# A change to a kernel

A Trainium2 kernel in Tile. Each change is traced through the code before it is run; then its result is given, and at the end why.

## The inputs

From the reference program:

~~~python
D_MODEL = 2048
BATCH = 1
SEQ = 512
DEPTH = 1
CHUNK = 64
N_MIXERS = 4
CONV_KERNEL = 31
LN_EPS = 1e-5
RWKV_HEAD_DIM = 64
RWKV_HEADS = D_MODEL // RWKV_HEAD_DIM
DECAY_LORA = 96
AAA_LORA = 96
GATE_LORA = 256
GN_EPS = 64e-5
SHORT_KERNEL = 3
FOX_HEAD_DIM = 128
FOX_HEADS = D_MODEL // FOX_HEAD_DIM
Q_BLOCK = 128
D_FF = 4 * D_MODEL
RMS_EPS = 1e-6
kernel_name = "hybrid_conformer_rwkv7_shortconv_fox_trunk"
_drawn_inputs = setup_inputs
def setup_inputs(seed: int = 0) -> dict:
    key = jax.random.key(seed)
    ks = iter(jax.random.split(key, 48))
    D = D_MODEL
    nA, nB, nC, nD = (_n_layers_of(m) for m in range(N_MIXERS))
    H, N = RWKV_HEADS, RWKV_HEAD_DIM
    def nrm(shape, scale):
        return jax.random.normal(next(ks), shape, jnp.float32) * scale
    def gain(shape):
        return 1.0 + nrm(shape, 0.02)
    inp = {}
    inp["x"] = nrm((BATCH, SEQ, D), 1.0)
    inp["norm1_g"] = gain((DEPTH, D))
    inp["norm2_g"] = gain((DEPTH, D))
    inp["mlp_w1"] = nrm((DEPTH, D, D_FF), D ** -0.5)
    inp["mlp_w2"] = nrm((DEPTH, D_FF, D), D_FF ** -0.5)
    inp["cc_w_in"] = nrm((nA, D, 2 * D), D ** -0.5)
    inp["cc_b_in"] = nrm((nA, 2 * D), 0.02)
    inp["cc_dw"] = nrm((nA, CONV_KERNEL, D), CONV_KERNEL ** -0.5)
    inp["cc_dw_b"] = nrm((nA, D), 0.02)
    inp["cc_ln_g"] = gain((nA, D))
    inp["cc_ln_b"] = nrm((nA, D), 0.02)
    inp["cc_w_out"] = nrm((nA, D, D), D ** -0.5)
    inp["cc_b_out"] = nrm((nA, D), 0.02)
    inp["rw_mu"] = jax.random.uniform(next(ks), (nB, 6, D), jnp.float32)
    inp["rw_w_rkv"] = nrm((nB, 3, D, D), D ** -0.5)
    inp["rw_w0"] = jax.random.uniform(next(ks), (nB, D), jnp.float32, -6.0, -1.0)
    inp["rw_w1"] = nrm((nB, D, DECAY_LORA), D ** -0.5)
    inp["rw_w2"] = nrm((nB, DECAY_LORA, D), 0.5 * DECAY_LORA ** -0.5)
    inp["rw_a0"] = nrm((nB, D), 0.02)
    inp["rw_a1"] = nrm((nB, D, AAA_LORA), D ** -0.5)
    inp["rw_a2"] = nrm((nB, AAA_LORA, D), AAA_LORA ** -0.5)
    inp["rw_g1"] = nrm((nB, D, GATE_LORA), D ** -0.5)
    inp["rw_g2"] = nrm((nB, GATE_LORA, D), GATE_LORA ** -0.5)
    inp["rw_k_k"] = 0.85 + nrm((nB, D), 0.1)
    inp["rw_k_a"] = 1.0 + nrm((nB, D), 0.1)
    inp["rw_r_k"] = nrm((nB, H, N), 0.1)
    inp["rw_gn_g"] = gain((nB, D))
    inp["rw_gn_b"] = nrm((nB, D), 0.02)
    inp["rw_w_o"] = nrm((nB, D, D), D ** -0.5)
    inp["sc_w_in"] = nrm((nC, D, 3 * D), D ** -0.5)
    inp["sc_conv_w"] = nrm((nC, SHORT_KERNEL, D), SHORT_KERNEL ** -0.5)
    inp["sc_w_out"] = nrm((nC, D, D), D ** -0.5)
    w_qkv = nrm((nD, D, 3 * D), D ** -0.5)
    w_f = nrm((nD, D, FOX_HEADS), 0.1 * D ** -0.5)
    inp["fx_w_qkvf"] = jnp.concatenate([w_qkv, w_f], axis=-1)
    inp["fx_b_f"] = jax.random.uniform(next(ks), (nD, FOX_HEADS), jnp.float32, 1.0, 5.0)
    inp["fx_w_o"] = nrm((nD, D, D), D ** -0.5)
    inp["final_g"] = gain((D,))
    return inp
def setup_inputs(seed=0):
    import zlib
    import numpy as np
    out = dict(_drawn_inputs(seed))
    spreads = {}
    factors = {'norm1_g': 4.382,
     'norm2_g': 3.318,
     'cc_b_in': 4.415,
     'cc_ln_g': 4.163,
     'cc_ln_b': 5.001,
     'cc_b_out': 3.082,
     'final_g': 8.082,
     'cc_dw_b': 6.826}
    for name, (base, spread) in spreads.items():
        noise = np.random.default_rng([zlib.crc32(name.encode()), seed]).standard_normal(out[name].shape)
        drawn = base * np.exp(spread * noise) if base else spread * noise
        out[name] = __import__('jax').numpy.asarray(drawn.astype(out[name].dtype))
    for name, factor in factors.items():
        out[name] = (out[name] * factor).astype(out[name].dtype)
    return out
~~~

## The kernel

This version passes the check below. Parts that the changes do not touch are left out, as marked.

~~~python
from contextlib import ExitStack
import numpy as np
import concourse.bacc as bacc
import concourse.bass as bass
import concourse.tile as tile
from concourse import mybir
from concourse._compat import with_exitstack
from concourse.bass_utils import run_bass_kernel_spmd
from concourse.masks import make_identity
F32 = mybir.dt.float32
F32R = mybir.dt.float32r
AF = mybir.ActivationFunctionType
ALU = mybir.AluOpType
PSUM = bass.MemoryType.PSUM
P = 128
T = 512
D = 2048
FF = 8192
NT = D // P
NTOK = T // P
KC = 31
LN_EPS = 1e-5
RMS_EPS = 1e-6
GROUP = 8
NG = FF // P // GROUP
POOL_TAPS = 6
LAST_POOL = 8
PE_TAPS = (12, 10)
ACT_TAPS = (7, 3)
GATE_A = 15
GATE_B = 5
B_STEPS = (3, 2)
B_ACT = (1, 1)
B_PE = (4, 5)
B_SUMS = (2, 11, 13, 14)
B_DONE = 11
B_FROM = (6, 2)
C_EMIT = (3, 4, 8, 9)
AHEAD_OUT = (7, 9, 10, 11)
FIRST_POOL = 7
ADD_X = "ggvgvgggggvgggvg"
SQ_X = "avaavaavaavaavaa"
LO_W0 = "vvvvgvgg"
LO_A = "ggggvvgggvvvgvgg"
LO_B = "gvgvgvgvgvgvgvgv"
LO_C = "vvvg"
BLOCKS = ("11", "12", "21", "22")
LOADS = {"P1": ("11",), "P2": ("21",), "P3": (), "P4": (), "P5": ("12",), "P6": ("22",), "P7": ()}
ORDER = [("P1", 0), ("P5", 0), ("P2", 0), ("P1", 1), ("P5", 1), ("P6", 0), ("P6", 1), ("P3", 0), ("P3", 1), ("P7", 0),
         ("P7", 1), ("P2", 1), ("P4", 0), ("P4", 1)]
LEFT = {"P1": 0, "P4": 1, "P2": 2, "P5": 3, "P6": 4, "P7": 5, "P3": 6}
BANK = {"P1": "X", "P6": "X", "P7": "X", "P4": "X", "P5": "Y", "P3": "Y", "P2": "Z"}
READS = {"P1": "11", "P6": "12", "P7": "22", "P4": "21", "P5": "22", "P3": "12", "P2": "11"}
OPENS = ("P1", "P5", "P2")
V_G1, V_G2, V_BV, V_BG, V_DWB, V_LNG, V_LNB, V_BOUT = (16 * i for i in range(8))
V_DW = 128
V_END = V_DW + KC * NT
HT = T // 2
@with_exitstack
def trunk(ctx: ExitStack, tc: tile.TileContext, xT, vec, fg, w_in, w_out, w1, w2s, w2a, w2b, out):
    nc = tc.nc
    const = ctx.enter_context(tc.tile_pool(name="const", bufs=1))
    big = ctx.enter_context(tc.tile_pool(name="big", bufs=16))
    wts = ctx.enter_context(tc.tile_pool(name="wts", bufs=4))
    tmp = ctx.enter_context(tc.tile_pool(name="tmp", bufs=2))
    front = ExitStack()
    early = front.enter_context(tc.tile_pool(name="early", bufs=1))
    psm = ctx.enter_context(tc.tile_pool(name="psm", bufs=6, space=PSUM))
    psx = ctx.enter_context(tc.tile_pool(name="psx", bufs=2, space=PSUM))
    def bank(tag="mm"):
        return (psm if tag == "mm" else psx).tile([P, 512], F32, tag=tag, name=tag)
    def engine(letter):
        return nc.vector if letter == "v" else nc.gpsimd
    class Plain:
        def __init__(self, src, eng):
            self.src, self.eng = src, eng
        def load(self):
            pass
        def make(self, hi, lo, cut=None):
            raw = wts.tile([P, 1024], F32, tag="raw", name="raw", bufs=4)
            for sl in (slice(0, cut), slice(cut, 1024)) if cut else (slice(0, 1024),):
                nc.sync.dma_start(out=raw[:, sl], in_=self.src[:, sl])
                nc.scalar.copy(out=hi[:, sl], in_=raw[:, sl])
                (nc.vector if sl.stop == cut else self.eng).tensor_tensor(out=lo[:, sl], in0=raw[:, sl], in1=hi[:, sl].bitcast(F32), op=ALU.subtract)
    class Sums:
        def __init__(self, src):
            self.src = src
            self.raw = {}
        def get(self, b, hs):
            if (b, hs) not in self.raw:
                pool, tag = (wts, "raw") if b[1] == "2" else (mlp[0], "rb")
                t = pool.tile([P, 1024], F32, tag=tag, name=f"b{b}", bufs=4)
                nc.sync.dma_start(out=t, in_=self.src[BLOCKS.index(b), hs])
                self.raw[b, hs] = t
            return self.raw[b, hs]
    class Factor:
        def __init__(self, sums, product, hs):
            self.sums, self.product, self.hs = sums, product, hs
        def load(self):
            for b in LOADS[self.product]:
                self.sums.get(b, self.hs)
        def make(self, hi, lo):
            b11, b12, b21, b22 = (self.sums.raw.get((b, self.hs)) for b in BLOCKS)
            sub = ALU.subtract
            if self.product == "P1":
                s = b11
            elif self.product == "P2":
                s = b21
            elif self.product == "P3":
                s = b22
            elif self.product == "P5":
                s = b11
                nc.gpsimd.tensor_tensor(out=s, in0=b12, in1=b11, op=sub)
            elif self.product == "P6":
                s = b11
                nc.gpsimd.tensor_tensor(out=s, in0=b22, in1=b11, op=sub)
            elif self.product == "P7":
                s = b12
                nc.gpsimd.tensor_tensor(out=s, in0=b22, in1=b12, op=sub)
            else:
                s = b11
                nc.gpsimd.tensor_tensor(out=s, in0=b21, in1=b11, op=sub)
            nc.scalar.copy(out=hi, in_=s)
            for sl in (slice(0, 512), slice(512, 1024)):
# ... lines 125 to 127 left out
    class Stream:
        AHEAD = 4
        LOAD = 2
        def __init__(self, items):
            self.items = items
            self.made = []
        def emit(self, cut=None):
            i = len(self.made)
            for x in self.items[i : i + self.LOAD + 1]:
                x.load()
            hi = wts.tile([P, 1024], F32R, tag="wh", name="wh")
            lo = wts.tile([P, 1024], F32R, tag="wl", name="wl")
            self.items[i].make(hi, lo, **({"cut": cut} if cut else {}))
            self.made.append((hi, lo))
        def get(self, i):
            while len(self.made) < min(i + 1 + self.AHEAD, len(self.items)):
                self.emit()
            return self.made[i]
    items = []
    for j in range(NT):
        items += [Plain(w_in[j, c], engine(LO_W0[4 * j + c]) if j < 2 else nc.gpsimd) for c in range(4)]
    for q in range(4):
        items += [Plain(w_out[q, c], nc.gpsimd) for c in range(0 if q else 4, 8)]
    for g in range(NG):
        items += [Plain(w1[g * GROUP + f, c], nc.gpsimd if c else nc.vector) for f in range(GROUP) for c in range(2)]
        if g < NG - 1:
            for q in range(2):
                sums = Sums(w2s[g, q])
                items += [Factor(sums, *x) for x in ORDER]
        else:
            items += [Plain(w2a[n, c], nc.gpsimd if c % 2 else nc.vector) for n in range(4) for c in range(2)]
    stream = Stream(items)
    cursor = [0]
    mlp = [None]
    def chunk():
        got = stream.get(cursor[0])
        cursor[0] += 1
        return got
    v = early.tile([P, V_END], F32, name="v")
    nc.scalar.dma_start(out=v[:, :V_DW], in_=vec[:, :V_DW])
    def col(base, j):
        return v[:, base + j : base + j + 1]
    ident = early.tile([P, P], F32, name="ident")
    ones = early.tile([P, P], F32, name="ones")
    nc.vector.memset(ones, 1.0)
    mean1 = early.tile([P, P], F32, name="mean1")
    nc.vector.memset(mean1, 1.0 / P)
    eps_rms = const.tile([P, 1], F32, name="eps_rms")
    nc.vector.memset(eps_rms, RMS_EPS)
    root0 = const.tile([P, 1], F32, name="root0")
    nc.scalar.activation(out=root0, in_=eps_rms, func=AF.Sqrt)
    NU = 3
    us = [early.tile([P, KC - 1 + T], F32, name=f"u{i}") for i in range(NU)]
    for u in us:
        nc.vector.memset(u[:, : KC - 1], 0.0)
    def inv_sqrt(var, eps_tile, eps, n):
        s = tmp.tile([P, n], F32, tag="st", name="s", bufs=12)
        nc.scalar.activation(out=s, in_=var, func=AF.Sqrt, bias=eps_tile, scale=1.0)
        y = tmp.tile([P, n], F32, tag="st", name="y", bufs=12)
        nc.vector.reciprocal(out=y, in_=s)
        ve = tmp.tile([P, n], F32, tag="st", name="ve", bufs=12)
        nc.vector.tensor_scalar(out=ve, in0=var, scalar1=eps, scalar2=-0.5, op0=ALU.add, op1=ALU.mult)
        yy = tmp.tile([P, n], F32, tag="st", name="yy", bufs=12)
        nc.vector.tensor_tensor(out=yy, in0=y, in1=y, op=ALU.mult)
        nc.vector.tensor_tensor(out=yy, in0=yy, in1=ve, op=ALU.mult)
        r = tmp.tile([P, n], F32, tag="st", name="r", bufs=12)
        nc.vector.scalar_tensor_tensor(out=r, in0=yy, scalar=1.5, in1=y, op0=ALU.add, op1=ALU.mult)
        return r
    def col_sums(dst, acc):
        for b in range(NTOK):
            nc.tensor.matmul(out=dst[:, b : b + 1], lhsT=acc[:, b * P : (b + 1) * P], rhs=ones[:, 0:1], start=True, stop=True)
    def spread(cols):
        ps = bank("ax")
        for b in range(NTOK):
            nc.tensor.matmul(out=ps[:, b * P : (b + 1) * P], lhsT=cols[:, b : b + 1].broadcast_to([P, P]), rhs=ident, start=True, stop=True)
        return ps
    def split_scaled(src, g, name):
        hi = big.tile([P, T], F32R, tag="hh", name=f"{name}h")
        lo = big.tile([P, T], F32R, tag="hl", name=f"{name}l")
        nc.scalar.activation(out=hi, in_=src, func=AF.Copy, scale=g)
        nc.vector.scalar_tensor_tensor(out=lo, in0=src, scalar=g, in1=hi.bitcast(F32), op0=ALU.mult, op1=ALU.subtract)
        return hi, lo
    def mm3(ps, w, x, first, last, **how):
        (wh, wl), (xh, xl) = w, x
        nc.tensor.matmul(out=ps, lhsT=wh, rhs=xh, start=first, stop=False, **how)
        nc.tensor.matmul(out=ps, lhsT=wh, rhs=xl, start=False, stop=False, **how)
        nc.tensor.matmul(out=ps, lhsT=wl, rhs=xh, start=False, stop=last, **how)
    acc1 = early.tile([P, T], F32, name="acc1")
    acc2 = early.tile([P, T], F32, name="acc2")
    shift = const.tile([P, T], F32, name="shift")
    xt = [early.tile([P, T], F32, tag="xa", bufs=16, name=f"xt{k}") for k in range(NT)]
    h = [None] * NT
    pvg = [None] * NT
    def in_chunk(j, c):
        if c == 0:
            pvg[j] = (bank(), bank())
        w = chunk()
        for i in range(4):
            in_tile(j, 4 * c + i, w)
    def in_tile(j, k, w):
        wh, wl = w
        for o, ps in zip((0, P), pvg[j]):
            sl = slice(k % 4 * 2 * P + o, k % 4 * 2 * P + o + P)
            mm3(ps, (wh[:, sl], wl[:, sl]), h[k], k == 0, k == NT - 1)
    gated = {}
    def gate(j):
        pv, pg = pvg[j]
        tg = early.tile([P, T], F32, tag="t", name="tg", bufs=4)
        nc.vector.tensor_tensor(out=tg, in0=row1, in1=pg, op=ALU.mult)
        tv = early.tile([P, T], F32, tag="t", name="tv", bufs=4)
        nc.vector.tensor_tensor(out=tv, in0=row1, in1=pv, op=ALU.mult)
        sig = early.tile([P, T], F32, tag="t", name="sig", bufs=4)
        nc.scalar.activation(out=sig, in_=tg, func=AF.Sigmoid, bias=col(V_BG, j))
        gated[j] = (tv, sig)
    def glu(j):
        pv, sig = gated[j]
        nc.vector.scalar_tensor_tensor(out=us[j % NU][:, KC - 1 :], in0=pv, scalar=col(V_BV, j), in1=sig, op0=ALU.add, op1=ALU.mult)
    def conv(j, pool_taps):
        u = us[j % NU]
        dj = big.tile([P, T], F32, tag="da", name=f"d{j}")
        def tap(k):
            return u[:, k : k + T], v[:, V_DW + j * KC + k : V_DW + j * KC + k + 1]
        pacc = None
        for k in range(pool_taps):
            a, w = tap(k)
            prod = early.tile([P, T], F32, tag="prod", name="prod", bufs=3)
# ... lines 254 to 259 left out
            if pacc is None:
                pacc = early.tile([P, T], F32, tag="pacc", name="pacc", bufs=2)
# ... lines 262 to 280 left out
    def sums(j):
# ... lines 282 to 289 left out
        else:
            nc.gpsimd.tensor_tensor(out=acc1, in0=acc1, in1=dj, op=ALU.add)
            sq = early.tile([P, T], F32, tag="t", name="sq", bufs=4)
            nc.scalar.activation(out=sq, in_=dj, func=AF.Square)
            nc.gpsimd.tensor_tensor(out=acc2, in0=acc2, in1=sq, op=ALU.add)
    def run(gen):
        for _ in gen:
            pass
# ... lines 298 to 300 left out
    with tc.manual_schedule():
        begun = set()
        pending = None
        def add(item):
            eng, acc, sq = item
            if sq is not acc:
                eng.tensor_tensor(out=acc, in0=acc, in1=sq, op=ALU.add)
        stream.AHEAD = 0
        for k in range(NT):
# ... lines 310 to 320 left out
            sq = acc if first else early.tile([P, T], F32, tag="t", name="sq", bufs=4)
# ... lines 322 to 336 left out
        w1 = [chunk() for _ in range(4)]
        pvg[1] = (bank(), bank())
        st = bank("ax")
        col_sums(st, acc1)
        ms = tmp.tile([P, NTOK], F32, tag="st", name="ms", bufs=12)
# ... lines 342 to 344 left out
        row1 = early.tile([P, T], F32, tag="row", name="row1", bufs=2)
        nc.scalar.copy(out=row1, in_=spread(r))
# ... lines 347 to 349 left out
    for _ in range(4):
# ... lines 351 to 355 left out
    def out_ahead(c):
        raw = wts.tile([P, 1024], F32, tag="raw", name="raw", bufs=4)
        nc.sync.dma_start(out=raw, in_=w_out[0, c])
        for i in range(2):
            r = raw[:, i * 512 : (i + 1) * 512]
            hi = early.tile([P, 512], F32R, tag="xa", bufs=16, name="oh")
            lo = early.tile([P, 512], F32R, tag="xa", bufs=16, name="ol")
            nc.scalar.copy(out=hi, in_=r)
            engine(LO_C[c]).tensor_tensor(out=lo, in0=r, in1=hi.bitcast(F32), op=ALU.subtract)
            wo[2 * c + i] = (hi, lo)
    j = NT - 1
    diags = early.tile([P, max(*PE_TAPS, 1), P], F32, tag="dg", name="dg", bufs=1)
# ... lines 368 to 381 left out
    H = T // 2
    u = us[j % NU]
    dl = big.tile([P, T], F32, tag="da", name="dl")
    held = None
    class Half:
        def __init__(self, s):
            self.s = s
            self.sl = slice(s * H, (s + 1) * H)
            self.nv, self.np = ACT_TAPS[s], PE_TAPS[s]
        def tap(self, k):
            o = self.s * H + k
            return u[:, o : o + H], v[:, V_DW + j * KC + k : V_DW + j * KC + k + 1]
        def project(self, c):
            if c == 0:
                self.pv, self.pg = bank(), bank()
            wh, wl = held[c]
            for i in range(4):
                k = 4 * c + i
                x = (h[k][0][:, self.sl], h[k][1][:, self.sl])
                for o, ps in ((0, self.pv), (P, self.pg)):
                    sl = slice(i * 2 * P + o, i * 2 * P + o + P)
                    mm3(ps[:, :H], (wh[:, sl], wl[:, sl]), x, k == 0, k == NT - 1)
        def gate(self):
            tg = early.tile([P, H], F32, tag="t", name="tg", bufs=4)
            nc.vector.tensor_tensor(out=tg, in0=row1[:, self.sl], in1=self.pg[:, :H], op=ALU.mult)
            sig = early.tile([P, H], F32, tag="t", name="sig", bufs=4)
            nc.scalar.activation(out=sig, in_=tg, func=AF.Sigmoid, bias=col(V_BG, j))
            tv = early.tile([P, H], F32, tag="t", name="tv", bufs=4)
            nc.vector.tensor_tensor(out=tv, in0=row1[:, self.sl], in1=self.pv[:, :H], op=ALU.mult)
            nc.vector.scalar_tensor_tensor(out=u[:, KC - 1 + self.s * H : KC - 1 + (self.s + 1) * H], in0=tv,
                                           scalar=col(V_BV, j), in1=sig, op0=ALU.add, op1=ALU.mult)
        def act_taps(self, lo, hi):
            for k in range(lo, hi):
                a, w = self.tap(k)
                prod = early.tile([P, H], F32, tag="prod", name="prod", bufs=3)
                nc.scalar.activation(out=prod, in_=a, func=AF.Copy, scale=w)
                if k == 0:
                    self.pacc = early.tile([P, H], F32, tag="pah", name="pah", bufs=2)
                    nc.gpsimd.tensor_tensor(out=self.pacc, in0=prod, in1=shift[:, self.sl], op=ALU.subtract)
                else:
                    nc.gpsimd.tensor_tensor(out=self.pacc, in0=self.pacc, in1=prod, op=ALU.add)
        def pe_taps(self, lo, hi):
            if lo == 0:
                self.pe = bank()
            for n in range(lo, hi):
                nc.tensor.matmul(out=self.pe[:, :H], lhsT=diags[:, n, :], rhs=self.tap(KC - 1 - n)[0], start=n == 0, stop=n == self.np - 1)
        def dve_taps(self):
            dj = dl[:, self.sl]
            ca = [bank("ax")[:, :H], dj]
            end = KC - self.np
            for n, k in enumerate(range(self.nv, end)):
                c = ca[n % 2]
                a, w = self.tap(k)
                o = c
                if n == 0:
                    nc.vector.tensor_scalar(out=o, in0=a, scalar1=w, scalar2=col(V_DWB, j), op0=ALU.mult, op1=ALU.add)
                elif n == 1 and self.s:
                    nc.vector.tensor_scalar(out=o, in0=a, scalar1=w, scalar2=None, op0=ALU.mult)
                else:
                    nc.vector.scalar_tensor_tensor(out=o, in0=a, scalar=w, in1=self.pacc if n == 1 else c, op0=ALU.mult, op1=ALU.add)
                yield
            nc.vector.tensor_tensor(out=dj, in0=dj, in1=ca[0], op=ALU.add)
# ... lines 444 to 449 left out
        def cols(self, base, src, first, last):
            for b in range(2):
                o = b * P + (self.s * H if src.shape[-1] == T else 0)
                nc.tensor.matmul(out=self.st[:, base + b : base + b + 1], lhsT=src[:, o : o + P], rhs=ones[:, 0:1],
                                 start=first and b == 0, stop=last and b == 1)
        def base_sums(self):
            self.st = bank()
            self.cols(0, acc1, True, False)
            self.cols(2, acc2, False, False)
        def square(self):
            self.sq = early.tile([P, H], F32, tag="t", name="sq", bufs=4)
            nc.scalar.activation(out=self.sq, in_=dl[:, self.sl], func=AF.Square)
        def small(self, name):
            return tmp.tile([P, 2], F32, tag="st", name=name, bufs=12)
        def moments(self):
            m2 = tmp.tile([P, 4], F32, tag="st", name="m2", bufs=12)
            nc.vector.tensor_scalar(out=m2, in0=self.st[:, :4], scalar1=1.0 / D, scalar2=None, op0=ALU.mult)
            self.m, e2 = m2[:, :2], m2[:, 2:]
            var = self.small("var")
            nc.vector.tensor_tensor(out=var, in0=self.m, in1=self.m, op=ALU.mult)
            nc.vector.tensor_tensor(out=var, in0=e2, in1=var, op=ALU.subtract)
            self.var = self.small("var")
            nc.vector.tensor_scalar(out=self.var, in0=var, scalar1=0.0, scalar2=LN_EPS, op0=ALU.max, op1=ALU.add)
            self.root = self.small("root")
            nc.scalar.activation(out=self.root, in_=self.var, func=AF.Sqrt)
        def rstd(self):
            y = self.small("y")
            nc.vector.reciprocal(out=y, in_=self.root)
            yy = self.small("yy")
            nc.vector.tensor_tensor(out=yy, in0=y, in1=y, op=ALU.mult)
            nc.vector.scalar_tensor_tensor(out=yy, in0=yy, scalar=-0.5, in1=self.var, op0=ALU.mult, op1=ALU.mult)
            r = self.small("r")
            nc.vector.scalar_tensor_tensor(out=r, in0=yy, scalar=1.5, in1=y, op0=ALU.add, op1=ALU.mult)
            return r
        def put(self, i, cols):
            if i == 0:
                self.rows = bank("ax")
            for b in range(2):
                o = i * H + b * P
                nc.tensor.matmul(out=self.rows[:, o : o + P], lhsT=cols[:, b : b + 1].broadcast_to([P, P]), rhs=ident, start=True, stop=True)
            if i == 0:
                self.mean = early.tile([P, H], F32, tag="row", name="mean", bufs=2)
                nc.scalar.copy(out=self.mean, in_=self.rows[:, :H])
    vs = []
    class Norm:
        def __init__(self, k, halves, lo_eng):
            if len(vs) == k:
                vs.append((big.tile([P, T], F32R, tag="hh", name="vh"), big.tile([P, T], F32R, tag="hl", name="vl")))
            self.k, self.halves, self.lo_eng = k, halves, lo_eng
            sl = slice(halves[0].sl.start, halves[-1].sl.stop)
            self.hi, self.lo = (x[:, sl] for x in vs[k])
            self.d = d[k][:, sl]
        def centre(self):
            for x in self.halves:
                dx = d[self.k][:, x.sl]
                nc.vector.tensor_tensor(out=dx, in0=dx, in1=x.mean, op=ALU.subtract)
        def scale(self):
            for x in self.halves:
                dx = d[self.k][:, x.sl]
                nc.vector.tensor_tensor(out=dx, in0=dx, in1=x.rows[:, H:], op=ALU.mult)
            self.v = early.tile([P, H * len(self.halves)], F32, tag="t", name="vj", bufs=4)
            nc.scalar.activation(out=self.v, in_=self.d, func=AF.Silu, scale=col(V_LNG, self.k), bias=col(V_LNB, self.k))
            nc.scalar.copy(out=self.hi, in_=self.v)
        def rest(self):
            self.lo_eng.tensor_tensor(out=self.lo, in0=self.v, in1=self.hi.bitcast(F32), op=ALU.subtract)
    def pipeline(norms, after):
        for i, x in enumerate(norms):
            if i == 0:
                x.centre()
            if i + 1 < len(norms):
                norms[i + 1].centre()
            x.scale()
            if i:
                norms[i - 1].rest()
                after(i - 1)
        x.rest()
        after(i)
    def out_mm(ps, w, k, sl, first, last):
        wh, wl = w
        hi, lo = vs[k]
        for a, x in ((wh, hi), (wl, hi), (wh, lo)):
            for n in range(4):
                wsl = slice(n * P, (n + 1) * P)
                nc.tensor.matmul(out=ps[n][:, sl], lhsT=a[:, wsl], rhs=x[:, sl], start=first and a is wh and x is hi, stop=last and x is lo)
    with tc.manual_schedule():
        stream.AHEAD = 0
        held = [chunk() for _ in range(4)]
        A, B = Half(0), Half(1)
# ... lines 538 to 540 left out
        for _ in range(GATE_A):
# ... lines 542 to 548 left out
        for _ in range(GATE_B):
# ... lines 550 to 553 left out
        def b_act(n):
            while bact and n:
                k = bact.pop(0)
                B.act_taps(k, k + 1)
                n -= 1
        def b_steps(n):
            for _ in range(n):
                next(tb, None)
# ... lines 562 to 576 left out
        ps = [bank() for _ in range(4)]
        def during_a(k):
            if k >= B_FROM[0]:
                b_act(B_ACT[1])
            for _ in range(C_EMIT.count(k)):
                stream.emit()
            if k == B_DONE:
                b_act(B.nv)
                run(tb)
                B.square()
            elif k >= B_FROM[1]:
                b_steps(B_STEPS[1])
# ... lines 589 to 606 left out
        def after_b(k):
            out_mm(ps, wo[k], k, B.sl, False, k == NT - 1)
            if k < 8:
                for i in (2 * k, 2 * k + 1):
                    xr.append(early.tile([P, T], F32, tag="xa", bufs=16, name=f"xr{i}"))
                    nc.sync.dma_start(out=xr[i], in_=xT[:, i, :])
        pipeline([Norm(k, (B,), engine(LO_B[k])) for k in range(NT)], after_b)
        for _ in range(4):
# ... lines 615 to 618 left out
    for q in range(4):
# ... lines 620 to 626 left out
        for n in range(4):
# ... lines 628 to 631 left out
            else:
                sq = early.tile([P, T], F32, tag="t", name="sq", bufs=4)
# ... lines 634 to 637 left out
    acc = []
    row2 = None
    for g in range(NG):
        last = g == NG - 1
        a = []
        for f in range(GROUP):
            ps = bank()
            for c in range(2):
                wh, wl = chunk()
                for i in range(8):
                    k = 8 * c + i
                    sl = slice(i * P, (i + 1) * P)
                    mm3(ps, (wh[:, sl], wl[:, sl]), h2[k], k == 0, k == NT - 1)
            if row2 is None:
                st = bank("ax")
                col_sums(st, acc1)
                ms = tmp.tile([P, NTOK], F32, tag="st", name="ms", bufs=12)
                nc.vector.tensor_scalar(out=ms, in0=st[:, :NTOK], scalar1=1.0 / D, scalar2=None, op0=ALU.mult)
                r2 = spread(inv_sqrt(ms, eps_rms, RMS_EPS, NTOK))
                row2 = shift
                nc.scalar.copy(out=row2, in_=r2)
                for b in range(NTOK):
                    for n in range(4):
                        x2 = big.tile([P, 512], F32, tag="da", name=f"x2_{b}_{n}")
                        pt = bank("ax")
                        for i in range(4):
                            nc.tensor.transpose(out=pt[:, i * P : (i + 1) * P], in_=xt[4 * n + i][:, b * P : (b + 1) * P], identity=ident)
                        nc.scalar.copy(out=x2, in_=pt)
                        acc.append(x2)
                front.close()
                mlp[0] = ctx.enter_context(tc.tile_pool(name="mlp", bufs=4, reuse_waits="tile"))
            if f % 2 == 0:
                hi = mlp[0].tile([P, 7 * HT], F32R, tag="ah", name="ah")
                lo = mlp[0].tile([P, 7 * HT], F32R, tag="al", name="al")
                four = mlp[0].tile([P, 4 * HT], F32, tag="rb", name="four")
                a.append((hi, lo))
            here = four[:, f % 2 * T :][:, :T]
            nc.vector.scalar_tensor_tensor(out=here, in0=ps, scalar=0.0, in1=row2, op0=ALU.max, op1=ALU.mult)
            nc.scalar.activation(out=here, in_=here, func=AF.Square)
            if f % 2:
                if last:
                    parts = [(four, slice(0, 4 * HT))]
                else:
                    a21, a11, a22, a12 = (four[:, i * HT : (i + 1) * HT] for i in range(4))
                    sums = mlp[0].tile([P, 4 * HT], F32, tag="rb", name="sums")
                    s1, s2, s3, s4 = (sums[:, i * HT : (i + 1) * HT] for i in range(4))
                    nc.vector.tensor_tensor(out=s1, in0=a21, in1=a22, op=ALU.add)
                    nc.vector.tensor_tensor(out=s2, in0=s1, in1=a11, op=ALU.subtract)
                    nc.vector.tensor_tensor(out=s3, in0=a11, in1=a21, op=ALU.subtract)
                    nc.vector.tensor_tensor(out=s4, in0=a12, in1=s2, op=ALU.subtract)
                    parts = [(four[:, HT:], slice(0, 3 * HT)), (sums, slice(3 * HT, 7 * HT))]
                for x, sl in parts:
                    nc.scalar.copy(out=hi[:, sl], in_=x)
                    nc.vector.tensor_tensor(out=lo[:, sl], in0=x, in1=hi[:, sl].bitcast(F32), op=ALU.subtract)
        if not last:
            for q in range(2):
                banks = {}
                for product, hs in ORDER:
                    x = BANK[product]
                    if x not in banks:
                        banks[x] = [bank(), bank()]
                    wh, wl = chunk()
                    for s in range(2):
                        for i in range(2):
                            sl = slice(i * 512, (i + 1) * 512)
                            o = LEFT[product] * HT + s * P
                            left = tuple(y[:, o : o + P] for y in a[2 * hs + i])
                            mm3(banks[x][s], left, (wh[:, sl], wl[:, sl]), product in OPENS and hs == 0 and i == 0, hs == 1 and i == 1, skip_group_check=True)
                    if hs == 1:
                        row, col = (int(y) - 1 for y in READS[product])
                        for s in range(2):
                            x2 = acc[((2 if row == 0 else 0) + s) * 4 + 2 * q + col]
                            nc.vector.tensor_tensor(out=x2, in0=x2, in1=banks[x][s], op=ALU.add)
            continue
        a = [tuple(y[:, f % 2 * T :][:, :T] for y in a[f // 2]) for f in range(GROUP)]
        nk = GROUP // 2
        wl2 = [[None] * 4 for _ in range(4)]
        for n in range(4):
            ps = [bank() for _ in range(NTOK)]
            for c in range(nk // 2):
                wh, wl = chunk()
                for i in range(2):
                    k = 2 * c + i
                    for b in range(NTOK):
                        bl = slice(b * P, (b + 1) * P)
                        sl = slice(i * 512, (i + 1) * 512)
                        mm3(ps[b], (a[k][0][:, bl], a[k][1][:, bl]), (wh[:, sl], wl[:, sl]), k == 0, k == nk - 1)
            for b in range(NTOK):
                x2 = acc[b * 4 + n]
                nc.vector.tensor_tensor(out=x2, in0=x2, in1=ps[b], op=ALU.add)
            for m in range(4):
                raw = wts.tile([P, 1024], F32, tag="raw", name="raw", bufs=4)
                nc.sync.dma_start(out=raw[:, :512], in_=w2b[n, m])
                hi = big.tile([P, 512], F32R, tag="hh", name="w2h")
                lo = big.tile([P, 512], F32R, tag="hl", name="w2l")
                nc.scalar.copy(out=hi, in_=raw[:, :512])
                engine("vg"[m % 2]).tensor_tensor(out=lo, in0=raw[:, :512], in1=hi.bitcast(F32), op=ALU.subtract)
                wl2[n][m] = (hi, lo)
    fgt = []
    for i in range(2):
        t = wts.tile([P, 1024], F32, tag="raw", name="fgt", bufs=4)
        nc.scalar.dma_start(out=t, in_=fg[i * 1024 : (i + 1) * 1024].partition_broadcast(P))
        fgt += [t[:, :512], t[:, 512:]]
    for b in range(NTOK):
        bl = slice(b * P, (b + 1) * P)
        ss = tmp.tile([P, 5], F32, tag="st", name="ss", bufs=12)
        pieces = [slice(n * 512, (n + 1) * 512) for n in range(4)]
        if b == NTOK - 1:
            pieces[3:] = [slice(1536, 1792), slice(1792, D)]
        xs = []
        for i, cs in enumerate(pieces):
            n = cs.start // 512
            ws = slice(cs.start - n * 512, cs.stop - n * 512)
            ps = bank()[:, : cs.stop - cs.start]
            for kk in range(4):
                ak = a[4 + kk]
                wh, wl = wl2[kk][n]
                mm3(ps, (ak[0][:, bl], ak[1][:, bl]), (wh[:, ws], wl[:, ws]), kk == 0, kk == 3)
            x3 = acc[b * 4 + n][:, ws]
            nc.vector.tensor_tensor(out=x3, in0=x3, in1=ps, op=ALU.add)
            sq = mlp[0].tile([P, 1024], F32, tag="rb", name="sq")
            nc.scalar.activation(out=sq[:, : cs.stop - cs.start], in_=x3, func=AF.Square, accum_out=ss[:, i : i + 1])
            if i < len(pieces) - 1:
                nc.gpsimd.tensor_tensor(out=x3, in0=x3, in1=fgt[n][:, ws], op=ALU.mult)
            xs.append(x3)
        total, root, y, ve, r = (tmp.tile([P, 1], F32, tag="st", name=f"r{i}", bufs=12) for i in range(5))
        with tc.manual_schedule():
            nc.vector.tensor_reduce(out=total, in_=ss[:, : len(xs)], axis=mybir.AxisListType.X, op=ALU.add)
            nc.scalar.activation(out=root, in_=total, func=AF.Sqrt, bias=eps_rms, scale=1.0 / D)
            nc.vector.tensor_scalar(out=ve, in0=total, scalar1=-0.5 / D, scalar2=-0.5 * RMS_EPS, op0=ALU.mult, op1=ALU.add)
            nc.vector.tensor_tensor(out=x3, in0=x3, in1=fgt[n][:, ws], op=ALU.mult)
# ... lines 769 to 771 left out
            for x3, cs in reversed(list(zip(xs, pieces))):
                nc.vector.tensor_scalar(out=x3, in0=x3, scalar1=r, scalar2=None, op0=ALU.mult)
                nc.sync.dma_start(out=out[bl, cs], in_=x3)
def _c(a):
    return np.ascontiguousarray(a)
def kernel(x, norm1_g, norm2_g, mlp_w1, mlp_w2, cc_w_in, cc_b_in, cc_dw, cc_dw_b, cc_ln_g, cc_ln_b,
           cc_w_out, cc_b_out, final_g, **unused):
    x, norm1_g, norm2_g, mlp_w1, mlp_w2, cc_w_in, cc_b_in, cc_dw, cc_dw_b, cc_ln_g, cc_ln_b, cc_w_out, cc_b_out, final_g = (
        np.asarray(a) for a in (x, norm1_g, norm2_g, mlp_w1, mlp_w2, cc_w_in, cc_b_in, cc_dw, cc_dw_b, cc_ln_g, cc_ln_b,
                                cc_w_out, cc_b_out, final_g))
    def cols(a):
        return a.reshape(NT, P).T
    arrays = {}
    arrays["xT"] = _c(x[0].T.reshape(NT, P, T).transpose(1, 0, 2))
    dw = cc_dw[0].T.reshape(NT, P, KC).transpose(1, 0, 2).reshape(P, NT * KC)
    arrays["vec"] = _c(np.concatenate([
        cols(norm1_g[0]), cols(norm2_g[0]), cols(cc_b_in[0, :D]), cols(cc_b_in[0, D:]), cols(cc_dw_b[0]),
        cols(cc_ln_g[0]), cols(cc_ln_b[0]), cols(cc_b_out[0]), dw], axis=1))
    arrays["fg"] = _c(final_g)
    wi = cc_w_in[0].reshape(4, 4, P, 2, NT, P)
    arrays["w_in"] = _c(wi.transpose(4, 0, 2, 1, 3, 5).reshape(NT, 4, P, 1024))
    wo = cc_w_out[0].reshape(8, 2, P, 4, 512)
    arrays["w_out"] = _c(wo.transpose(3, 0, 2, 1, 4).reshape(4, 8, P, 1024))
    a1 = mlp_w1[0].reshape(2, 8, P, FF // P, P)
    arrays["w1"] = _c(a1.transpose(3, 0, 2, 1, 4).reshape(FF // P, 2, P, 1024))
    a2 = mlp_w2[0].reshape(NG, 2, 2, 2, P, 2, 2, 512)
    arrays["w2s"] = _c(a2[: NG - 1].transpose(0, 5, 3, 6, 1, 4, 2, 7).reshape(NG - 1, 2, 4, 2, P, 1024))
    a2 = mlp_w2[0][-8 * P : -4 * P].reshape(2, 2, P, 4, 512)
    arrays["w2a"] = _c(a2.transpose(3, 0, 2, 1, 4).reshape(4, 2, P, 1024))
    arrays["w2b"] = _c(mlp_w2[0][-4 * P:].reshape(4, P, 4, 512).transpose(0, 2, 1, 3))
    nc = bacc.Bacc("TRN2", target_bir_lowering=False, num_devices=1, dynamic_dma_scratch_size=1024)
    args = [nc.dram_tensor(f"in_{n}", a.shape, mybir.dt.from_np(a.dtype), kind="ExternalInput").ap() for n, a in arrays.items()]
    out = nc.dram_tensor("out_0", (T, D), F32, kind="ExternalOutput").ap()
    with tile.TileContext(nc) as tc:
        trunk(tc, *args, out)
    r = run_bass_kernel_spmd(nc, [{f"in_{n}": a for n, a in arrays.items()}], core_ids=[0])
    return r.results[0]["out_0"].reshape(1, T, D)
~~~

## The check

Each version is built for the chip and then run in the instruction-level simulator with its race detector on. The run must end, and the outputs must be finite and agree with the reference within bounds. A version can fail by a data race, a semaphore race, a deadlock, NaN or inf, wrong values, a read of memory that it has not written, or a refusal by the build. The simulator fills memory that was never written with NaN and refuses most reads of bytes that still belong to an earlier tile. Tile gives a tile its slot at its first write; tiles of one tag take their slots in the order in which the code first writes them, while other ready work may be reordered; a deadlock over slots is found when the kernel is built.

## Change 1, to the kernel above

~~~diff
--- before.py
+++ after.py
@@ -46,9 +46,10 @@
 LO_C = "vvvg"
 BLOCKS = ("11", "12", "21", "22")
 LOADS = {"P1": ("11",), "P2": ("21",), "P3": (), "P4": (), "P5": ("12",), "P6": ("22",), "P7": ()}
-ORDER = [("P1", 0), ("P5", 0), ("P2", 0), ("P1", 1), ("P5", 1), ("P6", 0), ("P6", 1), ("P3", 0), ("P3", 1), ("P7", 0),
-         ("P7", 1), ("P2", 1), ("P4", 0), ("P4", 1)]
-LEFT = {"P1": 0, "P4": 1, "P2": 2, "P5": 3, "P6": 4, "P7": 5, "P3": 6}
+ORDER = [("P1", 0), ("P5", 0), ("P2", 0), ("P1", 1), ("P5", 1), ("P2", 1), ("P6", 0), ("P6", 1), ("P3", 0), ("P3", 1),
+         ("P7", 0), ("P7", 1), ("P4", 0), ("P4", 1)]
+LEFT = {"P1": 0, "P7": 1, "P4": 2, "P2": 3, "P5": 4, "P6": 5, "P3": 6}
+LATE = ("P1", "P5", "P2")
 BANK = {"P1": "X", "P6": "X", "P7": "X", "P4": "X", "P5": "Y", "P3": "Y", "P2": "Z"}
 READS = {"P1": "11", "P6": "12", "P7": "22", "P4": "21", "P5": "22", "P3": "12", "P2": "11"}
 OPENS = ("P1", "P5", "P2")
@@ -57,12 +58,17 @@
 V_END = V_DW + KC * NT
 HT = T // 2
 @with_exitstack
-def trunk(ctx: ExitStack, tc: tile.TileContext, xT, vec, fg, w_in, w_out, w1, w2s, w2a, w2b, out):
+def trunk(ctx: ExitStack, tc: tile.TileContext, xT, vec, fg, w_in, w_out, w1, w2s, w2b, out):
     nc = tc.nc
     const = ctx.enter_context(tc.tile_pool(name="const", bufs=1))
+    eps_rms = const.tile([P, 1], F32, name="eps_rms")
+    root0 = const.tile([P, 1], F32, name="root0")
+    const.tile([P, 72], F32, name="fill")
+    shift = const.tile([P, T], F32, name="shift")
     big = ctx.enter_context(tc.tile_pool(name="big", bufs=16))
     wts = ctx.enter_context(tc.tile_pool(name="wts", bufs=4))
     tmp = ctx.enter_context(tc.tile_pool(name="tmp", bufs=2))
+    tmp.tile([P, 32], F32, tag="fill", name="fill", bufs=1)
     front = ExitStack()
     early = front.enter_context(tc.tile_pool(name="early", bufs=1))
     psm = ctx.enter_context(tc.tile_pool(name="psm", bufs=6, space=PSUM))
@@ -155,7 +161,9 @@
                 sums = Sums(w2s[g, q])
                 items += [Factor(sums, *x) for x in ORDER]
         else:
-            items += [Plain(w2a[n, c], nc.gpsimd if c % 2 else nc.vector) for n in range(4) for c in range(2)]
+            for q in range(2):
+                sums = Sums(w2s[g, q])
+                items += [Factor(sums, x, 0) for x, hs in ORDER if hs == 0]
     stream = Stream(items)
     cursor = [0]
     mlp = [None]
@@ -168,13 +176,11 @@
     def col(base, j):
         return v[:, base + j : base + j + 1]
     ident = early.tile([P, P], F32, name="ident")
-    ones = early.tile([P, P], F32, name="ones")
+    ones = early.tile([P, 1], F32, name="ones")
     nc.vector.memset(ones, 1.0)
     mean1 = early.tile([P, P], F32, name="mean1")
     nc.vector.memset(mean1, 1.0 / P)
-    eps_rms = const.tile([P, 1], F32, name="eps_rms")
     nc.vector.memset(eps_rms, RMS_EPS)
-    root0 = const.tile([P, 1], F32, name="root0")
     nc.scalar.activation(out=root0, in_=eps_rms, func=AF.Sqrt)
     NU = 3
     us = [early.tile([P, KC - 1 + T], F32, name=f"u{i}") for i in range(NU)]
@@ -195,7 +201,7 @@
         return r
     def col_sums(dst, acc):
         for b in range(NTOK):
-            nc.tensor.matmul(out=dst[:, b : b + 1], lhsT=acc[:, b * P : (b + 1) * P], rhs=ones[:, 0:1], start=True, stop=True)
+            nc.tensor.matmul(out=dst[:, b : b + 1], lhsT=acc[:, b * P : (b + 1) * P], rhs=ones, start=True, stop=True)
     def spread(cols):
         ps = bank("ax")
         for b in range(NTOK):
@@ -214,7 +220,6 @@
         nc.tensor.matmul(out=ps, lhsT=wl, rhs=xh, start=False, stop=last, **how)
     acc1 = early.tile([P, T], F32, name="acc1")
     acc2 = early.tile([P, T], F32, name="acc2")
-    shift = const.tile([P, T], F32, name="shift")
     xt = [early.tile([P, T], F32, tag="xa", bufs=16, name=f"xt{k}") for k in range(NT)]
     h = [None] * NT
     pvg = [None] * NT
@@ -450,7 +455,7 @@
         def cols(self, base, src, first, last):
             for b in range(2):
                 o = b * P + (self.s * H if src.shape[-1] == T else 0)
-                nc.tensor.matmul(out=self.st[:, base + b : base + b + 1], lhsT=src[:, o : o + P], rhs=ones[:, 0:1],
+                nc.tensor.matmul(out=self.st[:, base + b : base + b + 1], lhsT=src[:, o : o + P], rhs=ones,
                                  start=first and b == 0, stop=last and b == 1)
         def base_sums(self):
             self.st = bank()
@@ -674,65 +679,71 @@
             here = four[:, f % 2 * T :][:, :T]
             nc.vector.scalar_tensor_tensor(out=here, in0=ps, scalar=0.0, in1=row2, op0=ALU.max, op1=ALU.mult)
             nc.scalar.activation(out=here, in_=here, func=AF.Square)
-            if f % 2:
-                if last:
-                    parts = [(four, slice(0, 4 * HT))]
-                else:
-                    a21, a11, a22, a12 = (four[:, i * HT : (i + 1) * HT] for i in range(4))
-                    sums = mlp[0].tile([P, 4 * HT], F32, tag="rb", name="sums")
-                    s1, s2, s3, s4 = (sums[:, i * HT : (i + 1) * HT] for i in range(4))
-                    nc.vector.tensor_tensor(out=s1, in0=a21, in1=a22, op=ALU.add)
-                    nc.vector.tensor_tensor(out=s2, in0=s1, in1=a11, op=ALU.subtract)
-                    nc.vector.tensor_tensor(out=s3, in0=a11, in1=a21, op=ALU.subtract)
-                    nc.vector.tensor_tensor(out=s4, in0=a12, in1=s2, op=ALU.subtract)
-                    parts = [(four[:, HT:], slice(0, 3 * HT)), (sums, slice(3 * HT, 7 * HT))]
-                for x, sl in parts:
-                    nc.scalar.copy(out=hi[:, sl], in_=x)
-                    nc.vector.tensor_tensor(out=lo[:, sl], in0=x, in1=hi[:, sl].bitcast(F32), op=ALU.subtract)
+            def split(x, at):
+                sl = slice(at * HT, at * HT + x.shape[-1])
+                nc.scalar.copy(out=hi[:, sl], in_=x)
+                nc.vector.tensor_tensor(out=lo[:, sl], in0=x, in1=hi[:, sl].bitcast(F32), op=ALU.subtract)
+            a21, a11, a22, a12 = (four[:, i * HT : (i + 1) * HT] for i in range(4))
+            if last and f >= GROUP // 2:
+                split(here, f % 2 * 2)
+            elif f % 2 == 0:
+                sums = mlp[0].tile([P, 4 * HT], F32, tag="rb", name="sums")
+                s3, s1, s2, s4 = (sums[:, i * HT : (i + 1) * HT] for i in range(4))
+                split(a11, 0)
+                nc.vector.tensor_tensor(out=s3, in0=a11, in1=a21, op=ALU.subtract)
+                split(s3, 1)
+            else:
+                nc.vector.tensor_tensor(out=s1, in0=a21, in1=a22, op=ALU.add)
+                split(four[:, 2 * HT :], 2)
+                nc.vector.tensor_tensor(out=s2, in0=s1, in1=a11, op=ALU.subtract)
+                nc.vector.tensor_tensor(out=s4, in0=a12, in1=s2, op=ALU.subtract)
+                split(sums[:, HT:], 4)
+        def seven(q):
+            banks = {}
+            def part(product, hs, i, w):
+                x = BANK[product]
+                if x not in banks:
+                    banks[x] = [bank(), bank()]
+                sl = slice(i * 512, (i + 1) * 512)
+                end = hs == halves - 1 and i == 1
+                for s in range(2):
+                    o = LEFT[product] * HT + s * P
+                    left = tuple(y[:, o : o + P] for y in a[2 * hs + i])
+                    mm3(banks[x][s], left, tuple(y[:, sl] for y in w), product in OPENS and hs == 0 and i == 0, end, skip_group_check=True)
+                if end:
+                    row, col = (int(y) - 1 for y in READS[product])
+                    for s in range(2):
+                        x2 = acc[((2 if row == 0 else 0) + s) * 4 + 2 * q + col]
+                        nc.vector.tensor_tensor(out=x2, in0=x2, in1=banks[x][s], op=ALU.add)
+            halves = 1 if last else 2
+            late = []
+            for product, hs in ORDER:
+                if hs == halves:
+                    continue
+                w = chunk()
+                part(product, hs, 0, w)
+                late.append((product, hs, 1, w))
+                if not (hs == 1 and product in LATE[:-1]):
+                    for x in late:
+                        part(*x)
+                    late = []
         if not last:
             for q in range(2):
-                banks = {}
-                for product, hs in ORDER:
-                    x = BANK[product]
-                    if x not in banks:
-                        banks[x] = [bank(), bank()]
-                    wh, wl = chunk()
-                    for s in range(2):
-                        for i in range(2):
-                            sl = slice(i * 512, (i + 1) * 512)
-                            o = LEFT[product] * HT + s * P
-                            left = tuple(y[:, o : o + P] for y in a[2 * hs + i])
-                            mm3(banks[x][s], left, (wh[:, sl], wl[:, sl]), product in OPENS and hs == 0 and i == 0, hs == 1 and i == 1, skip_group_check=True)
-                    if hs == 1:
-                        row, col = (int(y) - 1 for y in READS[product])
-                        for s in range(2):
-                            x2 = acc[((2 if row == 0 else 0) + s) * 4 + 2 * q + col]
-                            nc.vector.tensor_tensor(out=x2, in0=x2, in1=banks[x][s], op=ALU.add)
+                seven(q)
             continue
-        a = [tuple(y[:, f % 2 * T :][:, :T] for y in a[f // 2]) for f in range(GROUP)]
-        nk = GROUP // 2
         wl2 = [[None] * 4 for _ in range(4)]
-        for n in range(4):
-            ps = [bank() for _ in range(NTOK)]
-            for c in range(nk // 2):
-                wh, wl = chunk()
-                for i in range(2):
-                    k = 2 * c + i
-                    for b in range(NTOK):
-                        bl = slice(b * P, (b + 1) * P)
-                        sl = slice(i * 512, (i + 1) * 512)
-                        mm3(ps[b], (a[k][0][:, bl], a[k][1][:, bl]), (wh[:, sl], wl[:, sl]), k == 0, k == nk - 1)
-            for b in range(NTOK):
-                x2 = acc[b * 4 + n]
-                nc.vector.tensor_tensor(out=x2, in0=x2, in1=ps[b], op=ALU.add)
-            for m in range(4):
-                raw = wts.tile([P, 1024], F32, tag="raw", name="raw", bufs=4)
-                nc.sync.dma_start(out=raw[:, :512], in_=w2b[n, m])
-                hi = big.tile([P, 512], F32R, tag="hh", name="w2h")
-                lo = big.tile([P, 512], F32R, tag="hl", name="w2l")
-                nc.scalar.copy(out=hi, in_=raw[:, :512])
-                engine("vg"[m % 2]).tensor_tensor(out=lo, in0=raw[:, :512], in1=hi.bitcast(F32), op=ALU.subtract)
-                wl2[n][m] = (hi, lo)
+        for q in range(2):
+            seven(q)
+            for n in (2 * q, 2 * q + 1):
+                for m in range(4):
+                    raw = wts.tile([P, 1024], F32, tag="raw", name="raw", bufs=4)
+                    nc.sync.dma_start(out=raw[:, :512], in_=w2b[n, m])
+                    wh = big.tile([P, 512], F32R, tag="hh", name="w2h")
+                    wl = big.tile([P, 512], F32R, tag="hl", name="w2l")
+                    nc.scalar.copy(out=wh, in_=raw[:, :512])
+                    engine("vg"[m % 2]).tensor_tensor(out=wl, in0=raw[:, :512], in1=wh.bitcast(F32), op=ALU.subtract)
+                    wl2[n][m] = (wh, wl)
+        a = [tuple(y[:, f % 2 * T :][:, :T] for y in a[f // 2]) for f in range(GROUP // 2, GROUP)]
     fgt = []
     for i in range(2):
         t = wts.tile([P, 1024], F32, tag="raw", name="fgt", bufs=4)
@@ -750,7 +761,7 @@
             ws = slice(cs.start - n * 512, cs.stop - n * 512)
             ps = bank()[:, : cs.stop - cs.start]
             for kk in range(4):
-                ak = a[4 + kk]
+                ak = a[kk]
                 wh, wl = wl2[kk][n]
                 mm3(ps, (ak[0][:, bl], ak[1][:, bl]), (wh[:, ws], wl[:, ws]), kk == 0, kk == 3)
             x3 = acc[b * 4 + n][:, ws]
@@ -795,9 +806,7 @@
     a1 = mlp_w1[0].reshape(2, 8, P, FF // P, P)
     arrays["w1"] = _c(a1.transpose(3, 0, 2, 1, 4).reshape(FF // P, 2, P, 1024))
     a2 = mlp_w2[0].reshape(NG, 2, 2, 2, P, 2, 2, 512)
-    arrays["w2s"] = _c(a2[: NG - 1].transpose(0, 5, 3, 6, 1, 4, 2, 7).reshape(NG - 1, 2, 4, 2, P, 1024))
-    a2 = mlp_w2[0][-8 * P : -4 * P].reshape(2, 2, P, 4, 512)
-    arrays["w2a"] = _c(a2.transpose(3, 0, 2, 1, 4).reshape(4, 2, P, 1024))
+    arrays["w2s"] = _c(a2.transpose(0, 5, 3, 6, 1, 4, 2, 7).reshape(NG, 2, 4, 2, P, 1024))
     arrays["w2b"] = _c(mlp_w2[0][-4 * P:].reshape(4, P, 4, 512).transpose(0, 2, 1, 3))
     nc = bacc.Bacc("TRN2", target_bir_lowering=False, num_devices=1, dynamic_dma_scratch_size=1024)
     args = [nc.dram_tensor(f"in_{n}", a.shape, mybir.dt.from_np(a.dtype), kind="ExternalInput").ap() for n, a in arrays.items()]
~~~

### Trace

1. The hunks, in order.
- `ORDER` moves `("P2", 1)` from index 11 to 5; `LEFT` is renumbered; `LATE` is new.
- `w2a` is dropped. `eps_rms`, `root0` and `shift` are declared earlier, and two `fill` tiles are added that nothing writes.
- The last group's items become 2 × 7 `Factor`s with `hs == 0`.
- `ones` shrinks to `[P, 1]`, and both printed matmuls take `rhs=ones`.
- The `ah`/`al` layout changes, and `sums` (tag `rb`) is first written at even `f`.
- `seven(q)` defers two `i = 1` halves and also serves the last group. It touches tags `mm`, `wh` and `wl` among others; the `w2b` loop after it touches `raw`, `hh`, `hl`.
- `a[4 + kk]` becomes `a[kk]`; `w2s` covers all 8 groups.

2. Does `LEFT` match what is written? The old pairing was P1–a11, P4–a22, P2–a12, P5–s1, P6–s2, P7–s3, P3–s4.
- Even `f`: `split(a11, 0)` fills slot 0 and `split(s3, 1)` fills slot 1.
- Odd `f`: `split(four[:, 2 * HT :], 2)` is 512 wide and puts a22, a12 in slots 2, 3. `split(sums[:, HT:], 4)` is 768 wide and puts s1, s2, s4 in slots 4, 5, 6, given `s3, s1, s2, s4 = ...`.
- The new `LEFT` gives P1 0, P7 1, P4 2, P2 3, P5 4, P6 5, P3 6. All seven pairs agree.
- At even `f` only a21 and a11 (`four[:, :T]`, just written through `here`) are read. a22 and a12 are first read at odd `f`.

3. In-place weight sums, per `hs`. The order is P1, P5, P2, P6, P3, P7, P4. `b11` becomes b12−b11 (P5), then b22 minus that (P6), then b21 minus that (P4). `b12` is overwritten by P7 after P5 has read it. `b22` is loaded for P6, before P3 and P7 fetch it. P2 only reads `b21`, so moving `("P2", 1)` alters no value. The filtered list of the last group keeps the same chain. The end of `make` is left out.

4. PSUM. `banks` holds X, Y, Z at two tiles each, which is the 6 slots of `psm`. `start` is true only for P1, P5, P2 at `hs == 0, i == 0`, the first matmul into each bank. The Trainium skill, "PSUM — Partial Sum Buffer", warns that a second opening matmul clears the bits of the whole bank; each bank here gets exactly one.
- Middle group: P1, P5, P2 run `i = 0` of `hs = 1`; at P2 the test `product in LATE[:-1]` is false and the three `i = 1` parts flush. X is read holding P1 before P6 adds. The later reads are X = P1+P6 (12), Y = P5+P3 (12), X with P7 (22), X with P4 (21).
- Last group: `halves = 1`, `hs == halves` skips the second half, and `end` falls on `hs == 0, i == 1`. The partial sums read are the same.
- The reads are VectorE adds with one PSUM input, ordered by Tile's tracking of the bank tile.

5. Last-group indices. A `w2s` row is g·1024 + hs·512 + i·256 + blockrow·128. With g = 7, `hs = 0` this is rows 7168..7679, which pair with `f` = 0..3 in `a[0]`, `a[1]`. `w2b` holds rows 7680..8191. For `f` = 4..7, `split(here, f % 2 * 2)` writes columns 0..511 or 512..1023, and the new `a` list reads exactly those as `a[0..3]`. Columns 1024 and up of those tiles are neither written nor read. There are 14 `chunk()` calls for 14 items.

6. Names. `split` closes over `hi`, `lo`, and the `w2b` loop now uses `wh`, `wl`. `a` is rebound only after `seven(1)`. `s1`, `s2`, `s4` and `sums` at odd `f` come from the preceding even trip.

7. Can the deferral deadlock `wh`/`wl` (4 slots)? P1,1 and P5,1 stay live until P2,1 is made. That is 3 tiles, so P2,1 finds a slot. The tiles after it wait only on matmuls whose operands exist.

8. Can `rb` (4 slots) deadlock? `b11` and `b21` live until P4 is made, and P4's `wh` slot needs P5,1 finished, which needs s1 of `a[3]`. So `four` and `sums` of `f = 6` must both get slots with at most two `b` tiles ahead of them.
- Items in a group: 0..15 are `w1`, 16 loads b11/0, 18 b21/0, 19 b11/1, 21 b21/1. `emit(j)` loads items j..j+2.
- With the class value `AHEAD = 4`, b11/1 loads at chunk 13, before `four` of `f = 6`: five tiles. The passing code would count the same five, so that value cannot be in force. The last printed assignment is `stream.AHEAD = 0`; lines 615 to 618 are left out.
- The old `sums` came after chunk 15, which bounds `AHEAD` at 1. At 1 the new order is b11/0 (chunk 13), `four`, `sums`, b21/0 (chunk 15): four tiles. At 0 it is `four`, `sums`, b11/0, then b21/0 at chunk 16.
- b11/1 and b21/1 take the slots that `four` and `sums` free after `f = 7`. Four `b` tiles then fill the tag until P4,0, which needs no `rb` slot.
- In the last group `f` ≥ 4 makes no `sums`, and each `q` loads two `b` tiles.

9. `raw`, `hh`, `hl` in the last group. b12 and b22 of `q = 0` are free after P7. At most the two of `q = 1` are live when the `w2b` loads begin, which leaves 2 slots. The 16 `w2h`/`w2l` tiles replace `h2`, last read at `f = 7`.

10. SBUF, against 224 KiB = 229376 B per partition, each tile rounded to 32 B.
- Fixed: `big` 98304, `wts` 49152, scratch 1024, `const` 32+32+288+2048 = 2400, `tmp` 384+128 = 512. The sum is 151392.
- `early`: 2496+512+32+512+6528+4096+32768+8192+4096+6144+4096+6144+2048 = 77664. The total is 229056, at most 320 B under the limit. The fills add 416 B and `ones` gives back 480 B, so this phase shrinks by 64 B whatever unprinted tiles add.
- `mlp`: 28672·2+16384 = 73728, total 225120, leaving at most 4256 B.

11. `ones` is written whole by `nc.vector.memset(ones, 1.0)` before `col_sums`, and names the same single column as `ones[:, 0:1]`. `eps_rms` keeps its memset before the `Sqrt`. The `fill` tiles are touched by no instruction, so they cause no read and no wait; on how a builder treats an unused tile the Trainium skill does not say.

12. Weighing. No printed line gives a wrong pairing, an unwritten read or an overflow. The riskiest new access is the earlier first write of `sums` in `rb`; it is closed because `s3` is written after chunk 13, with at most one `b` tile ahead of it. Remaining doubts, in order: a slot deadlock that depends on the unprinted `AHEAD`, then a refusal over the unused `fill` tiles or the tight space. The forecast is a pass.

Verdict before the run: it passes the check (chance of passing: 80 in 100).

### Result

The version deadlocked.

~~~text
DeadlockException: Deadlock detected!
Tile b12_5962 (needed by I-5963, InstDMACopy from kernel.py::99) is waiting for a slot of tag 'raw' of pool 'wts' (bufs=4); all of that tag's slots are held by b12_5543, b12_5668, b22_5747, b22_5773.
Tile sums_5661 (needed by I-5664, InstTensorTensor from kernel.py::693) is waiting for a slot of tag 'rb' of pool 'mlp' (bufs=4); all of that tag's slots are held by b11_5511, b11_5620, b21_5585, four_5658.
If the tiles on a line above must be live at the same time, raise bufs= for their tag or give some of them another tag.
  line 814, in kernel: with tile.TileContext(nc) as tc:
~~~

## Trying a fix

Line two is the fault. `sums_5661` is `sums` of `f = 6`, needed by `s3`, the write that the change moved to even `f`. Tag `rb` already holds `four_5658` and `b11_5511`, `b21_5585`, `b11_5620`. Step 8 counts these five at `AHEAD = 4`, then dismisses it; the numbers fit 4. Chunk 13 runs `emit(17)`, and `LOAD = 2` reaches item 19, b11 of `hs = 1`. b11 and b21 of `hs = 0` last until P4, whose `wh` slot needs earlier `hs = 1` products, hence `a[3]`. Line one is that stall's echo: `b12_5962` waits behind b12 and b22 tiles that P7 must release. The repair must keep b11 of `hs = 1` behind `sums`. Looking one item ahead does so, costs no SBUF, and leaves the new layout and `seven` alone.

~~~diff
--- before.py
+++ after.py
@@ -134,5 +134,5 @@
     class Stream:
         AHEAD = 4
-        LOAD = 2
+        LOAD = 1
         def __init__(self, items):
             self.items = items
~~~

With `LOAD = 1`, chunk 13 reaches item 18. Then `rb` holds b11, b21, `four` and `sums`: four tiles. b11 of `hs = 1` comes at chunk 14 and b21 at chunk 16, and they take the slots that `four` and `sums` free after `f = 7`. Every weight still loads before its own `make`, and `Plain` loads nothing here. No space is added. The main risk is a fault behind this one, in the `fill` tiles or the tight SBUF. Chance of passing: 77 in 100.

The patched version passed the check.

The run confirms that loading one item less ahead removes the deadlock; it does not by itself prove a reading of `AHEAD`, and the patched version was not run on a chip. The tile numbers in the message do point to 4: with `LOAD = 2`, `b11_5620` comes before `four_5658` and `b12_5668` comes after `sums_5661` only at that value. No printed line sets 4 again after `stream.AHEAD = 0`, so the count in the try rests on lines that are left out. It cures the fault and gives up one item of load lead for the `Factor` tiles. The try's "whose `wh` slot needs earlier `hs = 1` products" is false for b21: P4's subtract writes `b11` and needs no `wh` slot. "The repair must keep b11 of `hs = 1` behind `sums`" is also too strong, since freeing b21 early would serve. No other printed place needs mending.

## Why change 1 failed

The count of five alone does not decide the case, because the passing kernel reaches the same five at `AHEAD = 4`, `LOAD = 2`. What likely protected it (not run): b21/0 is last read by P4's `tensor_tensor(out=s, in0=b21, in1=b11, op=sub)`, which needs only P6,0's reads of `b11`. P6,0 got a `wh` slot beside P1,1 and P5,1, so b21/0 could free its slot for `sums`.

The new `ORDER` puts `("P2", 1)` before `("P6", 0)`. The deciding rule is the check's: tiles of one tag are first written in code order. P2,1's `wh` copy needs b21/1, which queues behind `sums` in `rb`. P6,0's `wh` queues behind that copy, so P4,0's subtract never runs and b21/0 stays held.

`LOAD = 1` puts `sums` in the fourth slot, ahead of b11/1. Then `f = 7` finishes and two slots free. The cycle is real. The build stops it.

On a chip. The build stops while the instructions are being ordered, so no program exists and nothing reaches a chip.

The trace in hindsight. Step 8 counted five tiles at `AHEAD = 4`, then discarded the count: "The passing code would count the same five, so that value cannot be in force." That rested on "P4's `wh` slot needs P5,1 finished", which does not bind P4's read of `b21`: the in-place subtract comes before any write of `hi`. So 4 was never excluded. The bound "`AHEAD` at 1" has no ground, and step 12's "at most one `b` tile ahead of it" is false: the message names three. Step 8's line that b11/1 takes a slot freed by `four` or `sums` was false for the failing version; it holds in the patched version.

Step 7 checked only that P2,1 finds a `wh` slot. Its first write waits on b21/1 in `rb`, so "wait only on matmuls whose operands exist" is false. Step 3 tested the move of `("P2", 1)` for values alone. No printed line sets `AHEAD` again after 0, but with lines left out the five-tile case should have stayed open.

To carry over. When a change reorders prefetched items that share a pool tag, list each tile's last reader and follow the first-write order across both tags involved (`rb` and `wh` here). If the passing code shows the same overcount, find the read that freed a slot there and check that the new order still lets it run.
